# A change to a kernel

A Trainium2 kernel in raw Bass. Each change is traced through the code before it is run; then its result is given, and at the end why.

## The inputs

From the reference program:

~~~python
D_MODEL = 1024
BATCH = 1
SEQ = 1024
DEPTH = 2
N_A = DEPTH // 2
N_B = DEPTH - N_A
HEAD_DIM = 64
N_MAIN_HEADS = 12
D_MAIN = N_MAIN_HEADS * HEAD_DIM
N_MEM_HEADS = 4
D_MEMH = N_MEM_HEADS * HEAD_DIM
D_MIX = D_MAIN + D_MEMH
MEM_LEN = 256
D_DECAY_LORA = 64
D_AAA_LORA = 64
D_GATE_LORA = 160
D_SHIFT = 3 * D_MAIN + D_DECAY_LORA + D_AAA_LORA + D_GATE_LORA
D_IN_A = D_SHIFT + D_MEMH
D_IN_B = 2 * D_MAIN + D_MEMH
D_KV = 2 * D_MAIN + N_MAIN_HEADS
D_FF = 256 * (-(-8 * D_MODEL // (3 * 256)))
BLOCK_Q = 128
RMS_EPS = 1e-6
GN_EPS = 64e-5
ATTN_SCALE = HEAD_DIM ** -0.5
NEG_INF = -1e30
kernel_name = "rwkv7_fox_yoco_memory_hybrid"
_drawn_inputs = setup_inputs
def setup_inputs(seed: int = 0) -> dict:
    key = jax.random.key(seed)
    ks = iter(jax.random.split(key, 40))
    f32 = jnp.float32
    def nrm(shape, scale):
        return jax.random.normal(next(ks), shape, f32) * scale
    def gain(shape):
        return 1.0 + nrm(shape, 0.02)
    d = D_MODEL
    return {
        "x": nrm((BATCH, SEQ, d), 1.0),
        "mem": nrm((BATCH, MEM_LEN, d), 1.0),
        "mix_norm": gain((DEPTH, d)),
        "w_out": nrm((DEPTH, D_MIX, d), 0.5 * D_MIX ** -0.5),
        "mem_norm": gain((DEPTH, d)),
        "w_mem_kv": nrm((DEPTH, d, 2 * D_MEMH), d ** -0.5),
        "mem_q_gain": gain((DEPTH, HEAD_DIM)),
        "mem_k_gain": gain((DEPTH, HEAD_DIM)),
        "ffn_norm": gain((DEPTH, d)),
        "w_gate_up": nrm((DEPTH, d, 2 * D_FF), d ** -0.5),
        "w_down": nrm((DEPTH, D_FF, d), 0.5 * D_FF ** -0.5),
        "a_w_in": nrm((N_A, d, D_IN_A), d ** -0.5),
        "a_mu": jax.random.uniform(next(ks), (N_A, D_SHIFT), f32),
        "a_w0": nrm((N_A, D_MAIN), 0.5),
        "a_w_up": nrm((N_A, D_DECAY_LORA, D_MAIN), 0.1),
        "a_a0": nrm((N_A, D_MAIN), 0.5),
        "a_a_up": nrm((N_A, D_AAA_LORA, D_MAIN), 0.5 * D_AAA_LORA ** -0.5),
        "a_g_up": nrm((N_A, D_GATE_LORA, D_MAIN), D_GATE_LORA ** -0.5),
        "a_k_k": 0.85 + nrm((N_A, D_MAIN), 0.05),
        "a_k_a": 1.0 + nrm((N_A, D_MAIN), 0.05),
        "a_r_k": nrm((N_A, N_MAIN_HEADS, HEAD_DIM), 0.1),
        "a_lnx_g": gain((N_A, D_MAIN)),
        "a_lnx_b": nrm((N_A, D_MAIN), 0.02),
        "kv_norm": gain((d,)),
        "w_kv": nrm((d, D_KV), d ** -0.5),
        "b_f": 2.0 + nrm((N_MAIN_HEADS,), 0.5),
        "k_gain": gain((HEAD_DIM,)),
        "b_w_in": nrm((N_B, d, D_IN_B), d ** -0.5),
        "b_q_gain": gain((N_B, HEAD_DIM)),
    }
def setup_inputs(seed=0):
    import zlib
    import numpy as np
    out = dict(_drawn_inputs(seed))
    spreads = {}
    factors = {'mix_norm': 5.516,
     'mem_norm': 27.988,
     'mem_q_gain': 27.265,
     'mem_k_gain': 28.731,
     'ffn_norm': 20.93,
     'a_k_k': 64.0,
     'a_k_a': 3.89,
     'a_lnx_g': 64.0,
     'a_lnx_b': 64.0,
     'kv_norm': 50.464,
     'k_gain': 155.452,
     'b_q_gain': 51.049,
     'a_w0': 2.811,
     'a_w_up': 3.545,
     'b_f': 9.479}
    for name, (base, spread) in spreads.items():
        noise = np.random.default_rng([zlib.crc32(name.encode()), seed]).standard_normal(out[name].shape)
        drawn = base * np.exp(spread * noise) if base else spread * noise
        out[name] = __import__('jax').numpy.asarray(drawn.astype(out[name].dtype))
    for name, factor in factors.items():
        out[name] = (out[name] * factor).astype(out[name].dtype)
    return out
~~~

## The kernel

This version passes the check below. Parts that the changes do not touch are left out, as marked.

~~~python
from contextlib import ExitStack
from collections import namedtuple
import math
import numpy as np
import concourse.bass as bass
from concourse import mybir
ALU = mybir.AluOpType
ACT = mybir.ActivationFunctionType
F32 = mybir.dt.float32
F32R = mybir.dt.float32r
AX_X = mybir.AxisListType.X
P = 128
D = 1024
KT = D // P
T = 1024
TT = T // P
HALF = 512
M = 256
HD = 64
D_MAIN = 768
PAIRS = D_MAIN // P
MEM_PAIRS = 2
D_FF = 2816
FT = D_FF // P
# ... lines 25 to 64 left out
    place, at = {}, 0
# ... lines 66 to 69 left out
class Program:
# ... lines 71 to 108 left out
    def sb(self, ctx, name, shape, dt=F32):
        return ctx.enter_context(self.nc.sbuf_tensor(name, shape, dt))
# ... lines 111 to 114 left out
        self.strips, self.units, self.block_at = [], [], []
# ... lines 116 to 262 left out
    def plain_gemm(self, pe, u, banks, operand, kind="fm", width=T, before_k=None):
        nc = self.nc
        unit = self.units[u]
        bank = self.ps
        mm = None
# ... lines 268 to 317 left out
            self.ps = ctx.enter_context(nc.psum_tensor("ps", [P, 8, HALF], F32))
# ... lines 319 to 363 left out
    def const(self, name):
        a, b = self.place[name]
        return self.k[:, a:b]
    def mask_ht(self, name):
        return self.const(name).rearrange("p (a b c) -> p a b c", a=1, b=1).broadcast_to([P, 2, 2, C])
    def phase_load(self):
        nc, ins, ps = self.nc, self.ins, self.ps
        with ExitStack() as scope:
# ... lines 372 to 375 left out
            turned, params_turned = self.sem("turned"), self.sem("params_turned")
# ... lines 377 to 457 left out
            def _(pe):
                pe.wait_ge(consts_in, 16)
                for t in range(TT + M // P):
# ... lines 461 to 466 left out
                    mm.then_inc(turned, 1)
# ... lines 468 to 470 left out
                nc.tensor.transpose(ps[:, 4, 0:rows], stage[0:rows, :], self.const("ident")[0:rows, 0:rows]).then_inc(params_turned, 1)
# ... lines 472 to 483 left out
    def norm_act(self, act, gain, sq):
        for k in range(KT):
            self.nc.scalar.activation(self.hh[:, k, :], self.X[:, k, :], ACT.Copy, scale=self.param(gain, k)).then_inc(self.h_hi, 1)
# ... lines 487 to 491 left out
        self.nc.scalar.activation(sq[:, 0, :], self.bank2(3), ACT.Sqrt, scale=1.0 / D, bias=self.const("rms_eps")).then_inc(self.root, 1)
    def norm_dve(self, dve, gain, sq, rms):
        nc, ps = self.nc, self.ps
# ... lines 495 to 504 left out
        nc.vector.reciprocal(rms[:], sq[:, 0, :]).then_inc(self.rms_out, 1)
# ... lines 506 to 516 left out
        return before if i in (0, 2) else None
# ... lines 518 to 532 left out
    def norm_and_gemm(self, block, name, plan, work, gain):
        nc, ps = self.nc, self.ps
        sq, rms, scaled, evac = (work[n] for n in ("sq", "rms", "scaled", "evac"))
# ... lines 536 to 544 left out
        stored = [sem(f"stored{r}") for r in range(3)]
# ... lines 546 to 552 left out
        before = lambda i, kind: kinds[:i].count(kind)
# ... lines 554 to 583 left out
        def _(sp):
# ... lines 585 to 587 left out
            for i in range(n + 2):
# ... lines 589 to 604 left out
                sp.dma_start(dst, src).then_inc(stored[i % 3], 16)
            if save_x:
                sp.wait_ge(self.loaded, 16)
            for r in range(3):
                sp.wait_ge(stored[r], 16 * len(range(r, n, 3)))
        @block.gpsimd
        def _(pool):
            for j in range(split_from, split_to):
                if has_mem and j == self.first_block(s0 + MEM_SUM + 5):
                    pool.wait_ge(mem_ms, 1)
                    nc.gpsimd.tensor_tensor(self.mem_small[:, 2, :], self.mem_small[:, 1, :], self.const("minus_half")[:, 0:2], ALU.pow).then_inc(mem_rn, 1)
                self.split_block(pool, j)
        @block.scalar
        def _(act):
            link = self.linker(act, soft)
            self.norm_act(act, gain, sq)
            for i, (kind, c) in enumerate(plan):
# ... lines 622 to 632 left out
                if kind == "shift":
                    act.wait_ge(self.psum_free, i + 1)
                    if i >= 3:
                        act.wait_ge(stored[i % 3], 16 * (i // 3))
                    nc.scalar.activation(evac[:, i % 3, :], scaled[:, before(i, "shift") % 2, :], ACT.Copy,
                                         scale=self.param("one_minus_mu", c)).then_inc(shifted, 1)
# ... lines 639 to 651 left out
                for v in turned_after(i):
                    act.wait_ge(v_turned, before(v, "vt") + 1)
                    if v >= 3:
                        act.wait_ge(stored[v % 3], 16 * (v // 3))
                    nc.scalar.activation(evac[:, v % 3, :], self.bank2(3), ACT.Copy).then_inc(act_formed, 1)
                if i in heads:
                    act.wait_ge(head_sums, j + 1)
                    nc.scalar.activation(sq[:, j % 2, 0:w], self.bank2(3)[:, 0:w], ACT.Sqrt, scale=1.0 / HD,
                                         bias=self.const("rms_eps")).then_inc(head_root, 1)
                if kind == "f":
# ... lines 662 to 664 left out
                    nc.scalar.activation(sq[0:12, 0, :], sq[0:12, 0, :], ACT.Ln, bias=1.0).then_inc(soft, 1)
        @block.vector
        def _(dve):
# ... lines 668 to 671 left out
            for i, (kind, c) in enumerate(plan):
# ... lines 673 to 683 left out
                if i == MEM_SPREAD + 1 and has_mem:
                    dve.wait_ge(mem_bc, 1)
                    nc.vector.tensor_copy(self.mem_rms[:], ps[:, 6, 0:M]).then_inc(mem_out, 1)
# ... lines 687 to 689 left out
                if i >= 3 and kind not in ("shift", "vt"):
                    dve.wait_ge(stored[i % 3], 16 * (i // 3))
                if kind == "shift":
                    mu = self.param("mu", c) if c < 20 else self.param("mu_last")
                    j = before(i, "shift")
                    nc.vector.tensor_tensor(scaled[:, j % 2, :], u, rms[:], ALU.mult).then_inc(self.psum_free, 1)
                    dve.wait_ge(self.psum_free, i + 1)
                    dve.wait_ge(shifted, j + 1)
                    nc.vector.scalar_tensor_tensor(
                        out=out[:, 1:T], in0=scaled[:, j % 2, 0:T - 1], scalar=mu, in1=out[:, 1:T], op0=ALU.mult, op1=ALU.add).then_inc(formed, 1)
                elif kind == "memk":
                    nc.vector.tensor_tensor(out[:, 0:M], ps[:, 2 * (i % 3), 0:M], self.mem_rms[:], ALU.mult).then_inc(self.psum_free, 1)
# ... lines 702 to 706 left out
                elif kind == "vt":
# ... lines 708 to 710 left out
                    nc.vector.tensor_tensor(scaled[:, j % 2, :], u, rms[:], ALU.mult).then_inc(self.psum_free, 1)
# ... lines 712 to 723 left out
                if i in heads:
                    j, w = heads.index(i), M if kind == "memk" else T
                    dve.wait_ge(head_root, j + 1)
                    nc.vector.reciprocal(sq[:, j % 2, 0:w], sq[:, j % 2, 0:w]).then_inc(head_rn, 1)
# ... lines 728 to 765 left out
                        mm = nc.tensor.transpose(ps[:, 6 + t // 4, (t % 4) * P:(t % 4 + 1) * P], scaled[:, j % 2, t * P:(t + 1) * P], self.const("ident"))
# ... lines 767 to 784 left out
    def phase_project(self):
        nc, ps, X, st, bh, bl, tokens = self.nc, self.ps, self.X, self.st, self.bh, self.bl, self.tokens
        u0, end = self.first["proj"], self.first["out1"]
        N = len(PROJ_PAIRS)
# ... lines 789 to 804 left out
        values = [p for p in range(1, N + 1) if pairs[p][1][0] == "vt"]
# ... lines 806 to 809 left out
        with ExitStack() as ctx:
            self.phase_begins("proj")
            sg = self.sem
# ... lines 813 to 815 left out
            snapped, summed, scaled = sg("snapped"), sg("summed"), sg("scaled")
            head_sq, head_sums, head_root, head_rn, head_out = (sg("head_" + n) for n in ("sq", "sums", "root", "rn", "out"))
            v_turned, v_out, gate_out = sg("v_turned"), sg("v_out"), sg("gate_out")
            stored = [[sg(f"stored{r}_{i}") for i in range(2)] for r in range(2)]
# ... lines 820 to 822 left out
            def _(sp):
                def store(p, i):
# ... lines 825 to 827 left out
                    elif kind == "vt":
                        sp.wait_ge(v_out, values.index(p) + 1)
# ... lines 830 to 832 left out
                    sp.dma_start(two(dst), out(p, i)).then_inc(stored[p % 2][i], 16)
# ... lines 834 to 849 left out
                for r in range(2):
                    for i in range(2):
                        sp.wait_ge(stored[r][i], 16 * len(range(r or 2, N + 1, 2)))
# ... lines 853 to 857 left out
            def _(act):
# ... lines 859 to 865 left out
                def square_head(j):
                    p, i = heads[j]
                    act.wait_ge(scaled, scale_no(p, i))
# ... lines 869 to 871 left out
                def root_head(j):
                    act.wait_ge(head_sums, j + 1)
                    nc.scalar.activation(head_work(j), ps[:, 6:8, :], ACT.Sqrt, scale=1.0 / HD, bias=self.const("rms_eps")).then_inc(head_root, 1)
                def open_gate(p, i):
                    act.wait_ge(scaled, scale_no(p, i))
# ... lines 877 to 885 left out
                nc.scalar.activation(tokens[:, 0, :], ps[:, 6, 0:TT], ACT.Sqrt, scale=1.0 / D, bias=self.const("rms_eps")).then_inc(self.root, 1)
# ... lines 887 to 895 left out
                for p in range(1, N + 1):
# ... lines 897 to 908 left out
                    else:
                        act.wait_ge(stored[p % 2][0], 16 * ((p - 1) // 2))
# ... lines 911 to 925 left out
                    else:
                        act.wait_ge(stored[p % 2][1], 16 * ((p - 1) // 2))
# ... lines 928 to 934 left out
                    if "vt" in kinds:
                        act.wait_ge(v_turned, values.index(p - 1) + 1)
# ... lines 937 to 940 left out
                    if p == 1:
# ... lines 942 to 944 left out
                        nc.scalar.activation(f_soft, f_soft, ACT.Exp, scale=-1.0).then_inc(f_part, 1)
                    if p == 2:
                        act.wait_ge(f_part, 2)
                        nc.scalar.activation(f_soft, f_soft, ACT.Ln, bias=1.0).then_inc(f_part, 1)
# ... lines 949 to 957 left out
            def _(dve):
# ... lines 959 to 969 left out
                def scale(p, i):
                    if i == 0:
                        dve.wait_ge(summed, 3 * p)
                    else:
                        dve.wait_ge(snapped, 4 * p)
                        dve.wait_ge(summed, 3 * p - 1)
                    dve.wait_ge(rms_kept, 1)
                    tt(out(p, i), out(p, i), rms, ALU.mult).then_inc(scaled, 1)
                def finish_head(j):
                    p, i = heads[j]
                    dve.wait_ge(head_root, j + 1)
                    nc.vector.reciprocal(head_work(j), head_work(j)).then_inc(head_rn, 1)
# ... lines 982 to 996 left out
                nc.vector.reciprocal(tokens[:, 1, :], tokens[:, 0, :]).then_inc(self.rms_out, 1)
# ... lines 998 to 1007 left out
                for p in range(1, N + 1):
# ... lines 1009 to 1018 left out
                    tt(out(p, 0)[:, 0, :], out(p, 0)[:, 0, :], ps[:, b + 2, :], ALU.add).then_inc(summed, 1)
# ... lines 1020 to 1023 left out
                    tt(out(p, 1)[:, 1, :], out(p, 1)[:, 1, :], ps[:, b, :], ALU.add).then_inc(summed, 1)
# ... lines 1025 to 1034 left out
                    tt(out(p, 0)[:, 1, :], out(p, 0)[:, 1, :], ps[:, b + 1, :], ALU.add).then_inc(summed, 1)
# ... lines 1036 to 1038 left out
            def _(pe):
                mmul = nc.tensor.matmul
# ... lines 1041 to 1051 left out
                def head_sum(j):
# ... lines 1053 to 1056 left out
                    turned = sum(p < heads[j][0] for p in values)
                    if turned:
                        pe.wait_ge(v_out, turned)
# ... lines 1060 to 1062 left out
                def turn_values(p):
                    pe.wait_ge(scaled, scale_no(p, 1))
                    pe.wait_ge(head_root, heads_of(p)[-1] + 1)
                    if values.index(p):
                        pe.wait_ge(v_out, values.index(p))
# ... lines 1068 to 1077 left out
                for p in range(1, N + 1):
# ... lines 1079 to 1082 left out
                    if p > 2:
                        pe.wait_ge(snapped, 4 * (p - 2))
                        pe.wait_ge(summed, 3 * (p - 2))
# ... lines 1086 to 1103 left out
                    pe.wait_ge(summed, 3 * p - 1)
# ... lines 1105 to 1107 left out
    def phase_rwkv(self):
        nc, ins, ps = self.nc, self.ins, self.ps
        STEPS = T // 256
        S = PAIRS * STEPS
        NC = T // C
        with ExitStack() as ctx:
# ... lines 1114 to 1162 left out
            ident = self.const("ident")
# ... lines 1164 to 1200 left out
            def _(pe):
                mmul = nc.tensor.matmul
# ... lines 1203 to 1433 left out
            def _(act):
                copy = lambda out, x: nc.scalar.activation(out, x, ACT.Copy)
                def decay_sigmoid(p):
                    for j in range(2):
                        act.wait_ge(z_mm, 2 * p + j + 1)
                        act.wait_ge(cum_free, p)
                        nc.scalar.activation(cum[:, at_half(j)], side(j), ACT.Sigmoid, bias=self.param("a_w0", p)).then_inc(z_act, 1)
                def rate_sigmoid(p):
                    if p >= 2:
                        act.wait_ge(piece_mm, 5 * STEPS * (p - 1))
                    for j in range(2):
                        act.wait_ge(a_mm, 2 * p + j + 1)
                        nc.scalar.activation(a[:, p % 2, at_half(j)], side(j), ACT.Sigmoid, bias=self.param("a_a0", p)).then_inc(a_act, 1)
                def kk_square(p):
# ... lines 1448 to 1451 left out
                    nc.scalar.activation(sq[:], k[:, p % 2, :], ACT.Square, scale=self.param("a_k_k", p)).then_inc(kk_sq, 1)
                def decays(p, stage):
                    act.wait_ge(cum_done, p + 1)
                    if stage == 0:
                        nc.scalar.activation(cum[:], tmp[:], ACT.Exp, scale=DECAY).then_inc(cum_ready, 1)
                    else:
                        act.wait_ge(feat, p)
                        nc.scalar.activation(dec_upto, chunks(tmp[:]), ACT.Exp, scale=-DECAY).then_inc(dec_ready, 1)
                def key_rate(p):
# ... lines 1461 to 1463 left out
                    nc.scalar.activation(tmp[:], a[:, p % 2, :], ACT.Identity, scale=self.param("a_k_a", p),
                                         bias=self.param("one_minus_k_a", p)).then_inc(rate_done, 1)
# ... lines 1466 to 1474 left out
                def group_form(p, j):
                    act.wait_ge(gn_scaled, 2 * p + j + 1)
                    now = y[:, p % 2, at_half(j)]
                    nc.scalar.activation(now, now, ACT.Identity, scale=self.param("a_lnx_g", p), bias=self.param("a_lnx_b", p)).then_inc(gn_formed, 1)
# ... lines 1479 to 1510 left out
                nc.scalar.activation(lora[0:HD, :], lora[0:HD, :], ACT.Tanh).then_inc(lora_ready, 1)
# ... lines 1512 to 1551 left out
            def _(pool):
                def rsqrt(ready, buffer, done, p):
                    pool.wait_ge(ready, p + 1)
                    nc.gpsimd.tensor_tensor(buffer[:, 1, :], buffer[:, 0, :], self.const("minus_half"), ALU.pow).then_inc(done, 1)
# ... lines 1556 to 1577 left out
            def _(dve):
# ... lines 1579 to 1619 left out
                def group_norm(p, stage, j=0):
                    yp = y[:, p % 2, :]
                    if stage == "ms":
                        dve.wait_ge(gn_sum, p + 1)
                        ts(small_gn[:, 0, :], sums, 1.0 / HD, GN_EPS, ALU.mult, ALU.add).then_inc(gn_ms, 1)
# ... lines 1625 to 1763 left out
                for j in range(2):
                    group_norm(PAIRS - 1, "scale", j)
# ... lines 1766 to 1768 left out
    def spread(self, cols, slot, tiles=TT):
        nc, ps = self.nc, self.ps
        for t in range(tiles):
            for h in range(2):
                mm = nc.tensor.matmul(ps[h * HD:(h + 1) * HD, 2 * slot + t // 4, (t % 4) * P:(t % 4 + 1) * P],
                                      cols[:, 2 * t + h:2 * t + h + 1].broadcast_to([P, HD]), self.const("ident"), start=True, stop=True)
        return mm
    def phase_fox(self):
        nc, ps = self.nc, self.ps
        with ExitStack() as ctx:
            sb = lambda n, shape: self.sb(ctx, f"fox_{n}", shape)
            self.phase_begins("fox")
            sg = self.sem
# ... lines 1782 to 1784 left out
            prob, prob_t = sb("prob", [P, 2, 2, T]), sb("prob_t", [P, 2, 2, TT, P])
            least = sb("least", [P, 2, 2, 2])
            total, share = sb("total", [P, 2, 8]), sb("share", [P, 2, 8])
            scale = sb("scale", [P, 2, HALF])
            qk_in, rest_in, masked, mem_in = sg("qk_in"), sg("rest_in"), sg("masked"), sg("mem_in")
            scored, lowest, exped = sg("scored"), sg("lowest"), sg("exped")
            turned_d, turned_a, copied_d, copied_a = sg("turned_d"), sg("turned_a"), sg("copied_d"), sg("copied_a")
            shared, spread, scaled, summed, stored = sg("shared"), sg("spread"), sg("scaled"), sg("summed"), sg("stored")
            block = ctx.enter_context(nc.Block())
            units = [(p, t) for p in range(PAIRS) for t in (7, 3, 6, 2, 5, 1, 4, 0)]
            N = len(units)
            hs = (slice(0, HD), slice(HD, P))
            wide = lambda n: units[n][1] >= 4
            turns = lambda n: sum(2 if wide(m) else 1 for m in range(n))
            @block.sync
            def _(sp):
                for p in range(PAIRS):
                    b = p % 2
                    if p >= 2:
                        sp.wait_ge(stored, 2 * (p - 1))
# ... lines 1805 to 1814 left out
            def _(pool):
                future = self.const("future")
                for p in range(PAIRS):
                    pool.wait_ge(rest_in, 48 * (p + 1))
                    if p >= 2:
                        pool.wait_ge(lowest, 2 * TT * (p - 1))
                    for _, t in units[TT * p:TT * (p + 1)]:
# ... lines 1822 to 1825 left out
            def _(pe):
                mmul = nc.tensor.matmul
                def scores(n):
                    p, t = units[n]
                    b = p % 2
                    if n % TT == 0:
                        pe.wait_ge(qk_in, 32 * (p + 1))
                    nk = (t + 1) * P
                    pe.wait_ge(lowest, 2 * n)
                    for c in range(0, nk, HALF):
                        w = min(HALF, nk - c)
                        for h in range(2):
                            mm = mmul(ps[:, 2 * h + c // HALF, 0:w], q[hs[h], b, t * P:(t + 1) * P], k[hs[h], b, c:c + w], start=True, stop=True)
                    mm.then_inc(scored, 1)
                def values(n):
                    p, t = units[n]
                    b = p % 2
                    if n % TT == 0:
                        pe.wait_ge(rest_in, 48 * (p + 1))
                    pe.wait_ge(copied_d, turns(n + 1))
                    pe.wait_ge(copied_a, turns(n + 1))
                    if n % 4 == 0:
                        pe.wait_ge(stored, n // 4)
                    for j in range(t + 1):
                        for h in range(2):
                            mm = mmul(ps[hs[h], 6, n % 4 * P:(n % 4 + 1) * P], v[:, b, j, hs[h]], prob_t[:, n % 2, h, j, :], start=(j == 0), stop=(j == t))
                    if n % 4 == 3:
                        mm.then_inc(summed, 1)
                def turn(n, h):
                    p, t = units[n]
                    pe.wait_ge(exped, 2 * n + h + 1)
                    if wide(n):
                        pe.wait_ge(copied_d, turns(n) + h)
                        for j in range(4):
                            mm = nc.tensor.transpose(ps[:, 4, j * P:(j + 1) * P], prob[:, n % 2, h, j * P:(j + 1) * P], self.const("ident"))
                        mm.then_inc(turned_d, 1)
                        pe.wait_ge(copied_a, turns(n) + h)
                        for j in range(4, t + 1):
                            mm = nc.tensor.transpose(ps[:, 5, (j - 4) * P:(j - 3) * P], prob[:, n % 2, h, j * P:(j + 1) * P], self.const("ident"))
                        mm.then_inc(turned_a, 1)
                    else:
                        if h == 0:
                            pe.wait_ge(copied_d, turns(n))
                        else:
                            pe.wait_ge(copied_a, turns(n))
                        for j in range(t + 1):
                            mm = nc.tensor.transpose(ps[:, 4 + h, j * P:(j + 1) * P], prob[:, n % 2, h, j * P:(j + 1) * P], self.const("ident"))
                        mm.then_inc((turned_d, turned_a)[h], 1)
                def spread_shares(g):
                    pe.wait_ge(shared, g + 1)
                    for u in range(8):
                        mm = mmul(ps[hs[u % 2], 7, u // 2 * P:(u // 2 + 1) * P], share[:, g % 2, u:u + 1].broadcast_to([P, HD]),
                                  self.const("ident"), start=True, stop=True)
                    mm.then_inc(spread, 1)
                for i in range(N + 2):
                    if i < N:
                        scores(i)
                    if 1 <= i <= N:
                        turn(i - 1, 0)
                    if i >= 2:
                        values(i - 2)
                    if 1 <= i <= N:
                        turn(i - 1, 1)
                        if i % 4 == 0:
                            spread_shares(i // 4 - 1)
            @block.scalar
            def _(act):
                flat = lambda x: x.rearrange("p a c -> p (a c)")
                def turned_copy(n, h):
                    t = units[n][1]
                    if h == 0 and n >= 2:
                        act.wait_ge(copied_a, turns(n - 1))
                    if wide(n):
                        act.wait_ge(turned_a, turns(n) + h + 1)
                        nc.scalar.activation(flat(prob_t[:, n % 2, h, 4:t + 1, :]), ps[:, 5, 0:(t - 3) * P], ACT.Copy).then_inc(copied_a, 1)
                    elif h == 1:
                        act.wait_ge(turned_a, turns(n) + 1)
                        nc.scalar.activation(flat(prob_t[:, n % 2, h, 0:t + 1, :]), ps[:, 5, 0:(t + 1) * P], ACT.Copy).then_inc(copied_a, 1)
                for i in range(N + 1):
                    for h in range(2):
                        if i >= 1:
                            turned_copy(i - 1, h)
                        if i < N:
                            n, nk = i, (units[i][1] + 1) * P
                            act.wait_ge(lowest, 2 * n + h + 1)
                            if n >= 8 and n % 4 == 0 and h == 0:
                                act.wait_ge(shared, n // 4 - 1)
                            u = 2 * (n % 4) + h
                            nc.scalar.activation(prob[:, n % 2, h, 0:nk], prob[:, n % 2, h, 0:nk], ACT.Exp, bias=least[:, n % 2, h, 1:2], scale=-1.0,
                                                 accum_out=total[:, n // 4 % 2, u:u + 1]).then_inc(exped, 1)
            @block.vector
            def _(dve):
                link = self.linker(dve, self.vector_link)
                flat = lambda x: x.rearrange("p a c -> p (a c)")
                for i in range(N + 3):
                    n = i - 2
                    if 0 <= n < N and n % 4 == 3:
                        p, t = units[n]
                        dve.wait_ge(spread, n // 4 + 1)
                        for m in range(4):
                            last = nc.vector.tensor_tensor(scale[:, n // 4 % 2, m * P:(m + 1) * P], ps[:, 7, m * P:(m + 1) * P],
                                                           gate[:, p % 2, units[n - 3 + m][1] * P:(units[n - 3 + m][1] + 1) * P], ALU.mult)
                        last.then_inc(scaled, 1)
                    n = i
                    if n < N:
                        p, t = units[n]
                        nk = (t + 1) * P
                        dve.wait_ge(masked, 2 * (n + 1))
                        dve.wait_ge(scored, n + 1)
                        if n >= 2:
                            dve.wait_ge(turned_d, turns(n - 1))
                            dve.wait_ge(turned_a, turns(n - 1))
                    for h in range(2):
                        if n < N:
                            s = self.bank2(h)
                            if t:
                                link(nc.vector.tensor_tensor_reduce(
                                    out=prob[:, n % 2, h, 0:nk - P], in0=s[:, 0:nk - P], in1=decay[:, p % 2, h, 0:nk - P], scale=1.0, scalar=3e38,
                                    op0=ALU.add, op1=ALU.min, accum_out=least[:, n % 2, h, 0:1]))
                            nc.vector.tensor_tensor_reduce(
                                out=prob[:, n % 2, h, nk - P:nk], in0=s[:, nk - P:nk], in1=decay_masked[:, p % 2, h, nk - P:nk], scale=1.0,
                                scalar=least[:, n % 2, h, 0:1] if t else 3e38, op0=ALU.add, op1=ALU.min,
                                accum_out=least[:, n % 2, h, 1:2]).then_inc(lowest, 1)
                        m = n - 1
                        if 0 <= m < N:
                            tm = units[m][1]
                            if wide(m):
                                dve.wait_ge(turned_d, turns(m) + h + 1)
                                nc.vector.tensor_copy(flat(prob_t[:, m % 2, h, 0:4, :]), ps[:, 4, :]).then_inc(copied_d, 1)
                            elif h == 0:
                                dve.wait_ge(turned_d, turns(m) + 1)
                                nc.vector.tensor_copy(flat(prob_t[:, m % 2, h, 0:tm + 1, :]), ps[:, 4, 0:(tm + 1) * P]).then_inc(copied_d, 1)
                    n = i - 1
                    if 0 <= n < N and n % 4 == 3:
                        dve.wait_ge(exped, 2 * n + 2)
                        nc.vector.reciprocal(share[:, n // 4 % 2, :], total[:, n // 4 % 2, :]).then_inc(shared, 1)
                    n = i - 2
                    if 0 <= n < N and n % 4 == 3:
                        p, t = units[n]
                        dve.wait_ge(summed, n // 4 + 1)
                        dve.wait_ge(scaled, n // 4 + 1)
                        for m in range(4):
                            last = nc.vector.tensor_tensor(self.X[:, p, units[n - 3 + m][1] * P:(units[n - 3 + m][1] + 1) * P], ps[:, 6, m * P:(m + 1) * P],
                                                           scale[:, n // 4 % 2, m * P:(m + 1) * P], ALU.mult)
                        last.then_inc(stored, 1)
        self.phase_over()
    def phase_mem_attention(self, layer):
        nc, ps = self.nc, self.ps
        name = f"mem{layer}"
        with ExitStack() as ctx:
            sb = lambda n, shape: self.sb(ctx, f"{name}_{n}", shape)
            self.phase_begins(name)
# ... lines 1978 to 1989 stand in the diff
            loads = self.loads_after(refill.stop) if layer == 0 else []
# ... lines 1991 to 1997 stand in the diff
                    self.load_strip(sp, s)
            @block.gpsimd
            def _(pool):
                for j in refill:
                    self.split_block(pool, j)
# ... lines 2003 to 2101 stand in the diff
    def phase_out_and_ffn(self, l, scope):
        nc, ps = self.nc, self.ps
        self.st = self.sb(scope, f"stage{l}", [P, HK, HALF])
        acc = self.st[:, 0:2, :].rearrange("p a c -> p (a c)")
        s0 = self.first[f"out{l}"]
        with ExitStack() as ctx:
            self.alloc_h(ctx, f"o{l}")
            sq = self.sb(ctx, f"sq_o{l}", [P, 2, T])
            self.phase_mem_attention(l)
            split_from, split_to = self.block_upto, self.first_block(s0 + KT + 2)
            loads = self.loads_after(split_to)
            self.phase_begins(f"out{l}")
            kept = [self.sem(f"kept{k}") for k in range(KT - 1)]
            block = ctx.enter_context(nc.Block())
            @block.sync
            def _(sp):
                for i in range(KT + 1):
                    if i == 0:
                        sp.wait_ge(self.h_hi, MEM_PAIRS)
                        sp.wait_ge(self.h_lo, MEM_PAIRS)
                        sp.dma_start(self.X[:], self.x_dram).then_inc(self.loaded, 16)
                    else:
                        sp.wait_ge(self.psum_free, i)
                        sp.dma_start(self.x_dram[:, i - 1, :], self.X[:, i - 1, :]).then_inc(kept[i - 1] if i < KT else self.strip_kept, 16)
                    if i < len(loads):
                        self.load_strip(sp, loads[i])
            @block.gpsimd
            def _(pool):
                for j in range(split_from, split_to):
                    self.split_block(pool, j)
            @block.scalar
            def _(act):
                for k in range(PAIRS, KT):
                    nc.scalar.activation(self.hh[:, k, :], self.X[:, k, :], ACT.Copy).then_inc(self.h_hi, 1)
                for k in range(KT - 1):
                    act.wait_ge(self.psum_free, k + 1)
                    if k >= 2:
                        act.wait_ge(self.added, max(k - 2, 1))
                    nc.scalar.activation(sq[:, k % 2, :], self.X[:, k, :], ACT.Square).then_inc(self.squared, 1)
                    act.wait_ge(kept[k], 16)
                    nc.scalar.activation(self.X[:, k, :], self.X[:, k, :], ACT.Copy, scale=self.param(f"ffn_norm{l}", k))
            @block.vector
            def _(dve):
                for k in range(PAIRS, KT):
                    dve.wait_ge(self.h_hi, k - PAIRS + 1)
                    nc.vector.tensor_tensor(self.hl[:, k, :], self.X[:, k, :], self.hh[:, k, :].bitcast(F32), ALU.subtract).then_inc(self.h_lo, 1)
                dve.wait_ge(self.loaded, 16)
                for i in range(KT):
                    dve.wait_ge(self.block_done, self.done(s0 + i))
                    nc.vector.tensor_tensor(self.X[:, i, :], self.X[:, i, :], self.bank2(i % 3), ALU.add).then_inc(self.psum_free, 1)
                    if 1 <= i < KT - 1:
# ... lines 2153 to 2166 left out
    def phase_ffn(self, l, acc, scope):
        nc, ps, X, st = self.nc, self.ps, self.X, self.st
# ... lines 2169 to 2174 left out
        G = len(groups)
# ... lines 2176 to 2180 left out
        with ExitStack() as ctx:
# ... lines 2182 to 2186 left out
            sg = self.sem
            rms_spread, t_formed, t_hi, t_lo = sg("rms_spread"), sg("t_formed"), sg("t_hi"), sg("t_lo")
            snapped, summed, scaled, silu_done = sg("snapped"), sg("summed"), sg("scaled"), sg("silu")
            up_scaled, act_full = sg("up_scaled"), sg("act_full")
            act_stored, act_in = [sg(f"act_stored{r}") for r in range(2)], [sg(f"act_in{r}") for r in range(2)]
            act_hi, act_lo = sg("act_hi"), sg("act_lo")
            x_first, x_gate, x_up = sg("x_first"), sg("x_gate"), sg("x_up")
            kept, t_next = [sg(f"kept{k}") for k in range(KT - 2)], sg("t_next")
# ... lines 2195 to 2210 left out
            def _(sp):
                at = [0]
                def load_upto(u):
                    while at[0] < len(loads) and loads[at[0]] <= self.units[min(u, len(self.units) - 1)].strips[-1]:
# ... lines 2215 to 2242 left out
                for g in range(G):
                    for i in range(KT):
                        load_upto(d0 + KT * g + i + 4)
                load_upto(len(self.units))
# ... lines 2247 to 2251 left out
            def _(act):
                copy = lambda out, x: nc.scalar.activation(out, x, ACT.Copy)
# ... lines 2254 to 2258 left out
                def silu(f):
                    act.wait_ge(scaled, f + 1)
# ... lines 2261 to 2268 left out
                for k in range(KT):
                    if k == 2:
                        nc.scalar.activation(staged(1), X[:, KT - 1, :], ACT.Square).then_inc(self.squared, 1)
                    if k == KT - 1:
                        act.wait_ge(self.strip_kept, 16 * (l + 1))
                        act.wait_ge(self.squared, 1)
                        nc.scalar.activation(X[:, k, :], X[:, k, :], ACT.Copy, scale=self.param(f"ffn_norm{l}", k)).then_inc(self.squared, 1)
# ... lines 2276 to 2278 left out
                nc.scalar.activation(tokens[:, 0, :], ps[:, 6, 0:TT], ACT.Sqrt, scale=1.0 / D, bias=self.const("rms_eps")).then_inc(self.root, 1)
# ... lines 2280 to 2332 left out
                def keep(k):
                    act.wait_ge(self.psum_free, KT * (G - 1) + k + 1)
# ... lines 2335 to 2352 left out
            def _(dve):
# ... lines 2354 to 2358 left out
                def scale_gate(f):
# ... lines 2360 to 2362 left out
                    else:
                        dve.wait_ge(summed, 3 * f)
                    tt(gate(f), gate(f), rms, ALU.mult).then_inc(scaled, 1)
# ... lines 2366 to 2393 left out
                nc.vector.reciprocal(tokens[:, 1, :], tokens[:, 0, :]).then_inc(self.rms_out, 1)
# ... lines 2395 to 2409 left out
                for f in range(1, FT):
                    j, b = first(f), base(f + 1)
                    last = f == FT - 1
# ... lines 2413 to 2416 left out
                    tt(gate(f)[:, 0, :], gate(f)[:, 0, :], ps[:, b + 2, :], ALU.add).then_inc(summed, 1)
# ... lines 2418 to 2421 left out
                    tt(up(f)[:, 1, :], up(f)[:, 1, :], ps[:, b, :], ALU.add).then_inc(summed, 1)
# ... lines 2423 to 2427 left out
                    tt(gate(f)[:, 1, :], gate(f)[:, 1, :], ps[:, b + 1, :], ALU.add).then_inc(summed, 1)
# ... lines 2429 to 2455 left out
            def _(pe):
                mmul = nc.tensor.matmul
# ... lines 2458 to 2476 left out
                for f in range(1, FT):
# ... lines 2478 to 2480 left out
                    else:
                        pe.wait_ge(snapped, snaps(f - 1))
                        pe.wait_ge(summed, 3 * (f - 2))
# ... lines 2484 to 2496 left out
                    pe.wait_ge(summed, 3 * (f - 1) + 2)
                    self.product(pe, j + 6, b, 6, False, True)
                tile = lambda f0: lambda lo, k, part: (tile_hi, tile_lo)[lo](f0 + k)[:, part * HALF:(part + 1) * HALF]
                for g, (f0, _) in enumerate(groups):
                    for i in range(KT):
                        n = KT * g + i
                        if n < 2:
                            pe.wait_ge(snapped, snaps(FT - 1 + n))
                            pe.wait_ge(summed, 3 * (FT - 2 + n))
# ... lines 2506 to 2511 left out
    def phase_store(self):
        nc, ps = self.nc, self.ps
        with ExitStack() as ctx:
            xo = self.sb(ctx, "x_out", [P, TT, D])
            self.phase_begins("store")
            turned, even_out, odd_out = (self.sem(n) for n in ("turned", "even_out", "odd_out"))
# ... lines 2518 to 2520 left out
            def _(pe):
                for t in range(TT):
# ... lines 2523 to 2527 left out
                    mm.then_inc(turned, 1)
            @block.vector
            def _(dve):
                link = self.linker(dve, self.vector_link)
                for t in range(0, TT, 2):
                    dve.wait_ge(turned, t + 1)
                    nc.vector.tensor_copy(xo[:, t, :], self.bank2(t % 4)).then_inc(even_out, 1)
            @block.scalar
            def _(act):
                for t in range(1, TT, 2):
                    act.wait_ge(turned, t + 1)
                    nc.scalar.activation(xo[:, t, :], self.bank2(t % 4), ACT.Copy).then_inc(odd_out, 1)
# ... lines 2540 to 2564 left out
~~~

## The check

Each version is built for the chip and then run in the instruction-level simulator with its race detector on. The run must end, and the outputs must be finite and agree with the reference within bounds. A version can fail by a data race, a semaphore race, a deadlock, NaN or inf, wrong values, a read of memory that it has not written, or a refusal by the build. The simulator fills memory that was never written with NaN and refuses most reads of bytes that still belong to an earlier tile.

## Change 1, to the kernel above

~~~diff
--- before.py
+++ after.py
@@ -1978,12 +1978,12 @@
             sg = self.sem
             MT = M // P
             q, k, v = self.X[:, PAIRS:KT, :], self.mem_k, self.mem_v
-            prob, prob_t = sb("prob", [P, 2, 2, M]), sb("prob_t", [P, 2, 2 * MT, P])
+            prob, prob_t = sb("prob", [P, 3, 2, M]), sb("prob_t", [P, 2, 2 * MT, P])
             least = sb("least", [P, 2, 2])
             total, share = sb("total", [P, 2, 8]), sb("share", [P, 2, 8])
             scale = sb("scale", [P, 2, HALF])
             scored, lowest, exped = sg("scored"), sg("lowest"), sg("exped")
-            turned, copied_d, copied_a = sg("turned"), sg("copied_d"), sg("copied_a")
+            turned, copied = sg("turned"), sg("copied")
             shared, spread, scaled, summed, stored = sg("shared"), sg("spread"), sg("scaled"), sg("summed"), sg("stored")
             block = ctx.enter_context(nc.Block())
             refill = range(self.block_upto, self.first_block(self.first["out0"]) + 6) if layer == 0 else range(0)
@@ -1991,7 +1991,9 @@
             units = [(p, t) for p in range(MEM_PAIRS) for t in range(TT)]
             N = len(units)
             hs = (slice(0, HD), slice(HD, P))
-            banks = lambda n: ps[:, n % 2 * 2:n % 2 * 2 + 2, 0:M]
+            scores = lambda n: ps[:, n % 2 * 2:n % 2 * 2 + 2, 0:M]
+            turns = lambda n: ps[:, 4 + n % 2, :]
+            outs, shares = ps[:, 6, :], ps[:, 7, :]
             @block.sync
             def _(sp):
                 for s in loads:
@@ -2003,99 +2005,104 @@
             @block.tensor
             def _(pe):
                 mmul = nc.tensor.matmul
+                def score(n):
+                    p, t = units[n]
+                    if n >= 2:
+                        pe.wait_ge(exped, n - 1)
+                    for h in range(2):
+                        mm = mmul(scores(n)[:, h, :], q[hs[h], p, t * P:(t + 1) * P], k[hs[h], p, :], start=True, stop=True)
+                    mm.then_inc(scored, 1)
+                def turn(n):
+                    pe.wait_ge(exped, n + 1)
+                    if n >= 2:
+                        pe.wait_ge(copied, n - 1)
+                    for h in range(2):
+                        for j in range(MT):
+                            at = MT * h + j
+                            mm = nc.tensor.transpose(turns(n)[:, at * P:(at + 1) * P], prob[:, n % 3, h, j * P:(j + 1) * P], self.const("ident"))
+                    mm.then_inc(turned, 1)
+                def values(n):
+                    p, t = units[n]
+                    g = n // 4
+                    pe.wait_ge(copied, n + 1)
+                    if n % 4 == 0 and g >= 1:
+                        pe.wait_ge(stored, g)
+                    for j in range(MT):
+                        for h in range(2):
+                            mm = mmul(outs[hs[h], n % 4 * P:(n % 4 + 1) * P], v[:, p, j, hs[h]], prob_t[:, n % 2, MT * h + j, :],
+                                      start=(j == 0), stop=(j == MT - 1))
+                    if n % 4 == 3:
+                        mm.then_inc(summed, 1)
+                def spread_shares(g):
+                    pe.wait_ge(shared, g + 1)
+                    if g >= 1:
+                        pe.wait_ge(scaled, g)
+                    for u in range(8):
+                        mm = mmul(shares[hs[u % 2], u // 2 * P:(u // 2 + 1) * P], share[:, g % 2, u:u + 1].broadcast_to([P, HD]),
+                                  self.const("ident"), start=True, stop=True)
+                    mm.then_inc(spread, 1)
                 for i in range(N + 2):
-                    n = i
-                    if n < N:
-                        p, t = units[n]
-                        if n >= 2:
-                            pe.wait_ge(exped, n - 1)
-                        for h in range(2):
-                            mm = mmul(ps[:, n % 2 * 2 + h, 0:M], q[hs[h], p, t * P:(t + 1) * P], k[hs[h], p, :], start=True, stop=True)
-                        mm.then_inc(scored, 1)
-                    n = i - 2
-                    if 0 <= n < N:
-                        p, t = units[n]
-                        pe.wait_ge(copied_d, (n + 2) // 2)
-                        pe.wait_ge(copied_a, (n + 1) // 2)
-                        if n % 4 == 0:
-                            pe.wait_ge(stored, n // 4)
-                        for j in range(MT):
-                            for h in range(2):
-                                mm = mmul(ps[hs[h], 6, n % 4 * P:(n % 4 + 1) * P], v[:, p, j, hs[h]], prob_t[:, n % 2, MT * h + j, :],
-                                          start=(j == 0), stop=(j == MT - 1))
-                        if n % 4 == 3:
-                            mm.then_inc(summed, 1)
-                    n = i - 1
-                    if 0 <= n < N:
-                        pe.wait_ge(exped, n + 1)
-                        for h in range(2):
-                            for j in range(MT):
-                                at = MT * h + j
-                                mm = nc.tensor.transpose(ps[:, 4 + n % 2, at * P:(at + 1) * P], prob[:, n % 2, h, j * P:(j + 1) * P], self.const("ident"))
-                        mm.then_inc(turned, 1)
-                        if n % 4 == 3:
-                            pe.wait_ge(shared, n // 4 + 1)
-                            pe.wait_ge(scaled, n // 4)
-                            for u in range(8):
-                                mm = mmul(ps[hs[u % 2], 7, u // 2 * P:(u // 2 + 1) * P], share[:, n // 4 % 2, u:u + 1].broadcast_to([P, HD]),
-                                          self.const("ident"), start=True, stop=True)
-                            mm.then_inc(spread, 1)
+                    if i < N:
+                        score(i)
+                    if 1 <= i <= N:
+                        turn(i - 1)
+                        if i % 4 == 0:
+                            spread_shares(i // 4 - 1)
+                    if i >= 2:
+                        values(i - 2)
             @block.scalar
             def _(act):
                 for i in range(N + 2):
                     n = i
                     if n < N:
                         act.wait_ge(lowest, n + 1)
-                        if n >= 2:
-                            act.wait_ge(turned, n - 1)
+                        if n >= 3:
+                            act.wait_ge(turned, n - 2)
                         if n >= 8 and n % 4 == 0:
                             act.wait_ge(shared, n // 4 - 1)
                         for h in range(2):
                             u = 2 * (n % 4) + h
-                            last = nc.scalar.activation(prob[:, n % 2, h, :], ps[:, n % 2 * 2 + h, 0:M], ACT.Exp, bias=least[:, n % 2, h:h + 1], scale=-1.0,
+                            last = nc.scalar.activation(prob[:, n % 3, h, :], scores(n)[:, h, :], ACT.Exp, bias=least[:, n % 2, h:h + 1], scale=-1.0,
                                                         accum_out=total[:, n // 4 % 2, u:u + 1])
                         last.then_inc(exped, 1)
-                    n = i - 1
-                    if 0 <= n < N and n % 2 == 1:
-                        act.wait_ge(turned, n + 1)
-                        nc.scalar.activation(prob_t[:, 1].rearrange("p a c -> p (a c)"), ps[:, 5, :], ACT.Copy).then_inc(copied_a, 1)
-                    n = i - 2
-                    if 0 <= n < N and n % 4 == 3:
-                        act.wait_ge(spread, n // 4 + 1)
-                        if n >= 8:
-                            act.wait_ge(stored, n // 4 - 1)
-                        nc.scalar.activation(scale[:, n // 4 % 2, :], ps[:, 7, :], ACT.Copy).then_inc(scaled, 1)
+                    if i % 4 == 0 and i >= 4:
+                        g = i // 4 - 1
+                        act.wait_ge(spread, g + 1)
+                        if g >= 2:
+                            act.wait_ge(stored, g - 1)
+                        nc.scalar.activation(scale[:, g % 2, :], shares, ACT.Copy).then_inc(scaled, 1)
                     if i % 2 == 0 and 2 <= i < 2 + 2 * PAIRS:
                         c = i // 2 - 1
                         nc.scalar.activation(self.hh[:, c, :], self.X[:, c, :], ACT.Copy).then_inc(self.h_hi, 1)
             @block.vector
             def _(dve):
-                for i in range(N + 3):
+                for i in range(N + 2):
                     n = i
                     if n < N:
                         dve.wait_ge(scored, n + 1)
                         if n >= 2:
                             dve.wait_ge(exped, n - 1)
-                        nc.vector.tensor_reduce(least[:, n % 2, :], banks(n), AX_X, ALU.min).then_inc(lowest, 1)
+                        nc.vector.tensor_reduce(least[:, n % 2, :], scores(n), AX_X, ALU.min).then_inc(lowest, 1)
                     n = i - 1
                     if 0 <= n < N and n % 4 == 3:
+                        g = n // 4
                         dve.wait_ge(exped, n + 1)
-                        if n >= 8:
-                            dve.wait_ge(spread, n // 4 - 1)
-                        nc.vector.reciprocal(share[:, n // 4 % 2, :], total[:, n // 4 % 2, :]).then_inc(shared, 1)
-                    if 0 <= n < N and n % 2 == 0:
+                        if g >= 2:
+                            dve.wait_ge(spread, g - 1)
+                        nc.vector.reciprocal(share[:, g % 2, :], total[:, g % 2, :]).then_inc(shared, 1)
+                    if 0 <= n < N:
                         dve.wait_ge(turned, n + 1)
-                        nc.vector.tensor_copy(prob_t[:, 0].rearrange("p a c -> p (a c)"), ps[:, 4, :]).then_inc(copied_d, 1)
+                        nc.vector.tensor_copy(prob_t[:, n % 2].rearrange("p a c -> p (a c)"), turns(n)).then_inc(copied, 1)
                     if i % 2 == 1 and 3 <= i < 3 + 2 * PAIRS:
                         c = i // 2 - 1
                         dve.wait_ge(self.h_hi, c + 1)
                         nc.vector.tensor_tensor(self.hl[:, c, :], self.X[:, c, :], self.hh[:, c, :].bitcast(F32), ALU.subtract).then_inc(self.h_lo, 1)
-                    n = i - 2
-                    if 0 <= n < N and n % 4 == 3:
-                        p, t = units[n]
-                        dve.wait_ge(summed, n // 4 + 1)
-                        dve.wait_ge(scaled, n // 4 + 1)
-                        nc.vector.tensor_tensor(self.X[:, PAIRS + p, (t - 3) * P:(t + 1) * P], ps[:, 6, :], scale[:, n // 4 % 2, :], ALU.mult).then_inc(stored, 1)
+                    if i % 4 == 1 and i >= 5:
+                        g = i // 4 - 1
+                        p, t = units[4 * g + 3]
+                        dve.wait_ge(summed, g + 1)
+                        dve.wait_ge(scaled, g + 1)
+                        nc.vector.tensor_tensor(self.X[:, PAIRS + p, (t - 3) * P:(t + 1) * P], outs, scale[:, g % 2, :], ALU.mult).then_inc(stored, 1)
         self.block_upto = max(self.block_upto, refill.stop)
         self.raw_upto += len(loads)
         self.phase_over()
~~~

### Trace

1. The diff in order.
- Buffers: `prob` grows from 2 to 3 slots of [2, M]. `copied_d` and `copied_a` become one `copied`. Lambdas `scores` (banks 0-1 or 2-3) and `turns` (bank 4 or 5) are added, with `outs` (bank 6) and `shares` (bank 7).
- PE: the body is split into `score`, `turn`, `values` and `spread_shares`. `values(i - 2)` now comes last in a trip.
- ACT: writes `prob[:, n % 3]`, waits `turned` at n - 2 from n = 3, loses its odd `prob_t` copy, and copies `shares` at i = 4, 8, 12, 16 instead of 5, 9, 13, 17.
- DVE: runs N + 2 trips instead of N + 3, makes every `prob_t` copy, and does the final multiply at i = 5, 9, 13, 17.

2. Counts. `MEM_PAIRS` is 2 and TT is 8, so N = 16 and MT = 2. All three loops run i = 0..17. PE reaches `values(15)` at i = 17. ACT takes g = 0..3 at i = 4, 8, 12, 16. DVE copies n = 15 at i = 16 and multiplies g = 3 at i = 17. Does the shorter DVE loop lose a group? `i % 4 == 1 and i >= 5` gives 5, 9, 13, 17, hence g = 0..3; none is lost.

3. Operands. `scores(n)` is [128, 2, 256] in two banks and each matmul writes 256 fp32, half a bank. `turns(n)[:, at * P:(at + 1) * P]` has at = 0..3, columns 0 to 511. `prob_t[:, n % 2]` flattens to 4*128 = 512, matching the bank. `outs[hs[h], ...]` slices partitions of a view, as `self.const("ident")[0:rows, 0:rows]` does. ACT and DVE touch PSUM, Pool does not. Every name in the closures is defined above the blocks or inside its own block before it is used.

4. Is `prob` overwritten before its transpose? Exp(3) writes slot 0, last used by n = 0, and waits `turned >= 1`, which is turn(0). Exp(8) writes slot 2, last used by n = 5, and waits `turned >= 6`. Exp(15) writes slot 0 of n = 12 and waits 13. The reader uses `prob[:, n % 3, ...]` after `exped >= n + 1`. Three slots and the distance of three agree. The first three exps write fresh slots, each before its first read.

5. Transpose banks. Turn(2) writes bank 4 and waits `copied >= 1`, the copy of n = 0; turn(15) writes bank 5 and waits 14, the copy of n = 13. DVE reads bank 4 + n % 2 after `turned >= n + 1`. PE may then write only the other bank, so the skill page's same-bank collision cannot arise.

6. Does a copy overwrite `prob_t` while `values` reads it? Copy(n) has only `dve.wait_ge(turned, n + 1)`, and slot n % 2 was last read by values(n - 2). For n = 2: PE ends trip 2 with values(0), and turn(2) is issued in trip 3, so `turned >= 3` comes after values(0). For n = 9, values(7) is in trip 9 and turn(9) in trip 10. For n = 15, values(13) is in trip 15 and turn(15) in trip 16. The Trainium skill (TensorE: Matmul & The Clock Gate) states that MATMULs complete in program order, and a transpose is one. The move of `values` to the end of the trip leaves this intact. DVE's own earlier write is ordered too, since turn(n) waited for copy(n - 2).

7. Score banks and `least`. Score(n) waits `exped >= n - 1`, exp(n - 2), which followed `lowest` for n - 2; both readers are finished. DVE reads a bank before ACT, which waits `lowest >= n + 1`. The reduce of n waits exp(n - 2) before it rewrites `least[:, n % 2, :]`.

8. Totals and shares. Exp(8) rewrites `total` slot 0 after `shared >= 1`, and exp(12) slot 1 after `shared >= 2`. Reciprocal(0) waits `exped >= 4`, so all eight columns are there. Reciprocal(2) waits `spread >= 1` and reciprocal(3) waits 2, covering share reads of g - 2. `spread_shares(g)` waits `scaled >= g`, so ACT has left bank 7; ACT waits `spread >= g + 1` before reading.

9. Bank 6 and `scale`. Values(4) waits `stored >= 1`, values(8) 2, values(12) 3. DVE reads bank 6 after `summed >= g + 1`, the last matmul of unit 4g + 3, and PE cannot reopen it until `stored`. Does one `start=True` clear another open group? The two h outputs are on partitions 0-63 and 64-127, separate quadrants, and each unit ends both groups before the next starts. ACT rewrites `scale` slot 0 at g = 2 after `stored >= 1`, slot 1 at g = 3 after 2. The final multiply overwrites q columns of units 4g..4g+3 only after `summed`, which follows those scores on PE. The next scores read other columns.

10. Does ACT's earlier wait on `spread` close a circle? Trip 4: PE issues score(4) on `exped >= 3`; DVE reduces it; ACT does exp(4) with `turned >= 2`. PE turn(3) needs `exped >= 4` and `copied >= 2`. DVE does reciprocal(0) before waiting `turned >= 4`, so `shared` = 1 arrives, then `spread` = 1, then `scaled` = 1. Values(2) needs `copied >= 3`, made in DVE trip 3. Trip 5: score(5), turn(4) on `exped >= 5`, values(3) gives `summed` = 1; DVE copies n = 4 first, then multiplies. Values(4) in trip 6 gets `stored` = 1.

11. A middle and the last trip. Trip 8: exp(8) needs `shared >= 1` and `turned >= 6`, both past; `spread_shares(1)` needs `scaled >= 1` and `shared >= 2`, which DVE gives before it waits for turn(7). Trip 16: ACT waits `spread >= 4` and `stored >= 2`, the latter from DVE trip 9. PE gets `shared` = 4 from DVE trip 16. Trip 17: values(15) waits `copied >= 16` from DVE trip 16, and DVE waits `summed >= 4`. Everything drains.

12. Side work. `h_hi` for c is at ACT trip 2c + 2, and DVE waits for it at trip 2c + 3; c = 0..5 ends at trips 12 and 13. For c = 1, ACT first passes the trip 4 spread, which step 10 shows reachable. Counts seen by the following phase are unchanged.

13. Semaphores and space. `copied` is raised only by DVE, `exped` and `scaled` only by ACT, and the rest each by one engine, with monotone thresholds. `prob` grows by 2*256*4 = 2048 bytes a partition; the full total cannot be formed from the printed lines.

14. The riskiest new access is DVE's `tensor_copy` into `prob_t[:, n % 2]` for every n with only a `turned` wait. It is closed by PE placing values(n - 2) ahead of turn(n). No race, circular wait or unwritten read was found; the small growth in space is the remaining doubt. The forecast is a pass.

Verdict before the run: it passes the check (chance of passing: 92 in 100).

### Result

The version passed the check. It also gave the right result on a Trainium2 chip.

## Why change 1 passed

A near version failed with a data race:

~~~text
PsumBankConflict: PSUM bank conflict (core 0): DVE READ(ps) and the earlier PE WRITE(ps) both use PSUM bank 0, partitions 0-31, and nothing orders them: the earlier instruction is PE instruction #7228 and engine DVE is only synchronized with PE instructions through #7227.
Prior Instruction I-12253 :  PE Matmult out=[dt.float32@ps_set+256:[[4096, 128], [1, 256]]] in=[dt.float32@mem_keys_set:[[512, 64], [1, 256]], dt.float32@x_res_set+6272:[[8192, 64], [1, 128]]] start_tensor_calc=True stop_tensor_calc=True tile_size=(64, 128) tile_position=(0, 0) 
[cut]
~~~

From that version to this one (the hunks that bear on the fault; 5 others are left out):

~~~diff
--- before.py
+++ after.py
@@ -1991,10 +1991,8 @@
             units = [(p, t) for p in range(MEM_PAIRS) for t in range(TT)]
             N = len(units)
-            G = N // 4
             hs = (slice(0, HD), slice(HD, P))
-            scores = lambda n: ps[:, 0:2, n % 2 * M:(n % 2 + 1) * M]
-            turns = lambda n: ps[:, 2 + n % 2, :]
-            outs = lambda g: ps[:, 4 + g % 2, :]
-            shares = lambda g: ps[:, 6 + g % 2, :]
+            scores = lambda n: ps[:, n % 2 * 2:n % 2 * 2 + 2, 0:M]
+            turns = lambda n: ps[:, 4 + n % 2, :]
+            outs, shares = ps[:, 6, :], ps[:, 7, :]
             @block.sync
             def _(sp):
@@ -2013,5 +2011,5 @@
                         pe.wait_ge(exped, n - 1)
                     for h in range(2):
-                        mm = mmul(ps[:, h, n % 2 * M:(n % 2 + 1) * M], q[hs[h], p, t * P:(t + 1) * P], k[hs[h], p, :], start=True, stop=True)
+                        mm = mmul(scores(n)[:, h, :], q[hs[h], p, t * P:(t + 1) * P], k[hs[h], p, :], start=True, stop=True)
                     mm.then_inc(scored, 1)
                 def turn(n):
~~~

The place most easily broken is the score banks. `score(n)` waits only `pe.wait_ge(exped, n - 1)` (and nothing for n < 2), so PE runs one unit ahead while DVE reduces and ACT exponentiates unit n - 1. What keeps this right is `scores = lambda n: ps[:, n % 2 * 2:n % 2 * 2 + 2, 0:M]`: neighbouring units sit in banks 0-1 and 2-3, and the pair is reused only after the exp of n - 2, which itself followed that unit's reduce.

The near version had the same wait but `ps[:, 0:2, n % 2 * M:(n % 2 + 1) * M]`, both units as halves of banks 0 and 1. Its message names the PE write at `ps_set+256` with queries at `x_res_set+6272`, which is 6*1024 + 128: p = 0, t = 1, so `score(1)` with h = 0. The DVE read of bank 0 is likely the `tensor_reduce` of unit 0, which reads columns 0 to 255 and has waited only for `scored` of unit 0. The bytes are disjoint, yet the bank and partitions 0-31 are shared. The deciding rule, given by the message and by the PSUM skill page, is that engines must be ordered by bank and quadrant, not by address. The page reports such pairs as a hardware error on trn2; the near version's chip behaviour is not run.

The trace in hindsight. The forecast was right. Step 7 decided it, together with the bank pairs noted in step 1: `score(n)` waits for exp(n - 2), which followed `lowest` for that unit, while the neighbouring unit uses the other bank pair. Step 5 applied the same-bank rule to the transposes and steps 8 and 9 closed banks 7 and 6. The space doubt left open in steps 13 and 14, 2048 more bytes a partition with no printed total, is settled by the build succeeding. The circular-wait question of steps 10 and 11 is settled for this program by the completed runs. The riskiest place named in step 14, the `prob_t` copy, is soundly closed, though the near version's failure lay in the score banks.

To carry over. When a rewrite changes which PSUM banks a double-buffered score tile uses, check that the unit PE writes ahead lies in a different bank from the one DVE or ACT may still be reading; disjoint columns of one bank do not separate them.
